# A change to a kernel

A Trainium2 kernel in raw Bass. Each change is traced through the code before it is run; then its result is given, and at the end why.

## The inputs

From the reference program:

~~~python
D_MODEL = 1024
BATCH = 1
SEQ = 256
DEPTH = 2
GRID_W = 64
NA_HEADS = 8
NA_HEAD_DIM = 64
NA_WIDTH = NA_HEADS * NA_HEAD_DIM
NA_WIN_R = 8
NA_WIN_C = 16
DA_HEADS = 4
DA_HEAD_DIM = 64
DA_V_DIM = 2 * DA_HEAD_DIM
DA_WIDTH = DA_HEADS * DA_V_DIM
MIX_WIDTH = NA_WIDTH + DA_WIDTH
IN_COLS = 4 * NA_WIDTH + 4 * DA_WIDTH
Q_BLOCK = 128
T5_BUCKETS = 32
T5_MAX_EXACT = 8
T5_MAX_DIST = 128
NORM_EPS = 1e-6
SUBLN_EPS = 1e-5
N_A_LAYERS = DEPTH // 2
N_B_LAYERS = DEPTH - N_A_LAYERS
POOL_WINDOWS = (2, 4, 8, 16)
N_POOL_GROUPS = len(POOL_WINDOWS)
POOL_GROUP = D_MODEL // N_POOL_GROUPS
HEAD_DIM = 128
N_HEADS = D_MODEL // HEAD_DIM
MOBA_BLOCK = 256
MOBA_TOPK = 3
Q_CHUNK = 64
D_FF = ((8 * D_MODEL // 3 + 255) // 256) * 256
ROPE_THETA = 10000.0
EPS = 1e-6
N_SUBLAYERS = 3
N_MOD = 3 * N_SUBLAYERS
MACARON_WEIGHT = 0.5
_drawn_inputs = setup_inputs
def setup_inputs(seed=0):
    out = dict(first_inputs(seed))
    for name, value in second_inputs(seed + 1).items():
        if name != "x":
            out[name + "_2"] = value
    return out
def setup_inputs(seed=0):
    import zlib
    import numpy as np
    out = dict(_drawn_inputs(seed))
    spreads = {}
    factors = {'norm_g': 5.13,
     'na_rpb': 4.675,
     'subln_g': 8.0,
     'final_g': 4.998,
     'kv_norm_2': 5.571,
     'k_norm_2': 8.0,
     'q_norm_2': 8.0}
    for name, (base, spread) in spreads.items():
        noise = np.random.default_rng([zlib.crc32(name.encode()), seed]).standard_normal(out[name].shape)
        drawn = base * np.exp(spread * noise) if base else spread * noise
        out[name] = __import__('jax').numpy.asarray(drawn.astype(out[name].dtype))
    for name, factor in factors.items():
        out[name] = (out[name] * factor).astype(out[name].dtype)
    return out
~~~

## The kernel

This version passes the check below. Parts that the changes do not touch are left out, as marked.

~~~python
import math
from contextlib import ExitStack
import numpy as np
import concourse.bass as bass
from concourse import mybir
ALU = mybir.AluOpType
ACT = mybir.ActivationFunctionType
AX = mybir.AxisListType
F32 = mybir.dt.float32
F32R = mybir.dt.float32r
P = 128
D = 1024
T = 256
NT = T // P
KC = D // P
DEPTH = 2
# ... lines 17 to 28 stand in the diff
NEG = -1e30
N_VEC = 20
FOLDS = ((0, 1), (2, 3, 4, 5), (6, 7), (8, 9, 10), (11, 12, 13), (14, 15, 16), (17, 18), (19,))
QUAD = 32
QUIET = (("pool", ("up", 0, 1)), ("kv", ("up", 1, 0)))
ADA_RING = 4
# ... lines 35 to 52 left out
IN_GROUPS = (("q", "b"), ("k", "b"), ("v", "b"), ("q", "a"), ("k", "a"), ("v", "a"), ("g", "b"), ("g", "a"))
class Signals:
    def __init__(self, ctx, nc, known):
        self.ctx, self.nc, self.known = ctx, nc, known
        self.sems, self.count, self.seen = {}, {}, {}
    def sem(self, kind):
        if kind not in self.sems:
            self.sems[kind] = self.ctx.enter_context(self.nc.semaphore(kind))
        return self.sems[kind]
    def inc(self, kind, *key):
        self.count[kind] = self.count.get(kind, 0) + 1
        assert (kind, key) not in self.seen, (kind, key)
        self.seen[kind, key] = self.count[kind]
        return self.sem(kind), 1
    def same(self, kind, key, other, other_key):
        self.seen[kind, key] = (other, self.seen[other, other_key])
    def at(self, kind, *key):
        assert not self.known or (kind, key) in self.known, (kind, key)
        value = self.known.get((kind, key), 1)
        if isinstance(value, tuple):
            kind, value = value
        return self.sem(kind), value
# ... lines 75 to 95 left out
        column_groups(("up", layer, i), ffn_in[layer, i],
                      [((g * GC, (g + 1) * GC), (DFF + g * GC, DFF + (g + 1) * GC)) for g in range(NG)])
        row_pairs(("down", layer, i), ffn_out[layer, i])
    for layer in range(DEPTH):
# ... lines 100 to 127 left out
def program(nc, known, x_in, w_in, w_out, ffn_in, ffn_out, pool_w, w_kv, w_q, w_o, ada_w, kv_ada_w,
# ... lines 129 to 134 left out
    HALF_SLOTS = KC // 2
# ... lines 136 to 138 left out
    for layer in range(DEPTH):
# ... lines 140 to 167 left out
        for layer in range(DEPTH):
# ... lines 169 to 174 left out
    with ExitStack() as ctx:
        S = Signals(ctx, nc, known.get("signals", {}))
        job_bank, acc_bank = Banks(known.get("jobs", {})), Banks(known.get("accs", {}))
        def sb(name, shape, dt=F32, where=None):
# ... lines 179 to 192 left out
        ident = sb("ident", [P, P])
# ... lines 194 to 200 left out
        stat = sb("stat", [P, 64])
# ... lines 202 to 209 left out
        ffn_act = hn[:, 1, :].rearrange("p (r t c) -> p r t c", r=2, t=NT)
        with ExitStack() as one:
            qT = {b: sb(f"q{b}T", [P, 4, T], where=one) for b in "ab"}
            kT = {b: sb(f"k{b}T", [P, 4, T], where=one) for b in "ab"}
            vv = {b: sb(f"v{b}", [P, NT, 512], where=one) for b in "ab"}
            gg = {b: sb(f"g{b}", [P, NT, 512], where=one) for b in "ab"}
            lg1 = sb("lg1", [P, 2, NT, T], where=one)
            pr1 = sb("pr1", [P, 4, NT, T], where=one)
            pT1 = sb("pT1", [P, 2, NT, T], where=one)
            bias1 = sb("bias1", [P, BIASES, NT, T], where=one)
# ... lines 220 to 243 left out
        raw_in = [ctx.enter_context(nc.semaphore(f"raw_in{i}")) for i in range(RAW)]
        ada_in = [ctx.enter_context(nc.semaphore(f"ada_in{i}")) for i in range(ADA_RING)]
        bias_in = [ctx.enter_context(nc.semaphore(f"bias_in{i}")) for i in range(BIASES)]
        x_in_sem = [ctx.enter_context(nc.semaphore(f"x_loaded{t}")) for t in range(NT)]
# ... lines 248 to 251 left out
        row_out = {name: ctx.enter_context(nc.semaphore(f"row_out{i}")) for i, name in enumerate(ROWS)}
        row_in = {name: ctx.enter_context(nc.semaphore(f"row_in{i}")) for i, name in enumerate((*ROWS, "final"))}
        stores = [name for steps in ROW_STORES.values() for name in steps.values()]
        half_in = ctx.enter_context(nc.semaphore("first_half_loaded"))
        first_in = ctx.enter_context(nc.semaphore("first_constants_loaded"))
        const_in = ctx.enter_context(nc.semaphore("constants_loaded"))
        late_in = ctx.enter_context(nc.semaphore("late_constants_loaded"))
        mask_in = ctx.enter_context(nc.semaphore("mask_loaded"))
        out_sem = ctx.enter_context(nc.semaphore("out_stored"))
        first_consts = [(ident[:], identity), (gcols[:], norm_cols)]
        consts = [(bcols[:], ada_b_cols),
# ... lines 263 to 268 stand in the diff
            return stat[:, i:i + n]
        NORMS = {"a0": (0, None), "a1": (1, None), "f00": (3, (0, 1)), "pool": (4, (3, 4)),
                 "f01": (5, (6, 7)), "kv": (9, (9, 10)), "f10": (6, (11, 12)), "moba": (7, (14, 15)),
                 "f11": (8, (17, 18))}
        pool_units = set()
        for layer in range(DEPTH):
# ... lines 275 to 306 left out
        def na_stat(h):
            return 4 + 4 * (h % 4)
# ... lines 309 to 315 left out
        def da_stat(h, m):
            return 20 + 4 * (2 * (h % 2) + m)
# ... lines 318 to 329 left out
        def _(sp):
            sp.dma_start(x[:, 0, :], x_in[0:P, :]).then_inc(x_in_sem[0], 16)
            for u in range(NU):
# ... lines 333 to 335 left out
                into = raw[:, u % RAW, :].rearrange("p (k n) -> p k n", k=parts[0].shape[1])
# ... lines 337 to 350 left out
                for j in ada_at(u - 1):
                    if j >= ADA_RING:
                        sp.wait_ge(*S.at("ada_used", j - ADA_RING))
                    part, pair = divmod(j, HALF_SLOTS)
                    w, col = vec_src[part // 2]
                    col += 512 * (part % 2)
                    rows = w[2 * pair * P:(2 * pair + 2) * P, col:col + 512].rearrange("(k p) n -> p k n", p=P)
# ... lines 358 to 371 left out
        def _(pool):
# ... lines 373 to 400 left out
            def rope_keys(g):
                pool.wait_ge(*S.at("kv_copied", g))
                pool.wait_ge(*S.at("trig_ready"))
                for t in range(NT):
                    src = qk[:, t, g * 512:(g + 1) * 512].rearrange("p (h d) -> p h d", d=DH)
# ... lines 406 to 492 left out
        def _(act):
# ... lines 494 to 518 left out
            def stage_second(name, t, scale, shift, part, kind="xT_done"):
# ... lines 520 to 522 left out
                for k in (2 * part, 2 * part + 1):
                    kk = 4 + k
                    block_ = bank(b)[:, k * P:(k + 1) * P]
                    ins = act.activation(block_, block_, ACT.Identity, scale=scale[:, kk:kk + 1],
                                         bias=shift[:, kk:kk + 1] if shift is not None else 0.0)
# ... lines 528 to 539 left out
            def norm(name, last, front=norm_front):
# ... lines 541 to 552 left out
                stat, scaled = front(name, 1)
# ... lines 554 to 557 left out
            def copy_pT(into, b, width, *key):
                act.wait_ge(*S.at("pT_done", *key))
                act.activation(into, bank(b)[:, 0:width], ACT.Copy).then_inc(*S.inc("pT_ready", *key))
            def row_store(name):
# ... lines 562 to 565 left out
                act.activation(mod_lines[:, i % 2, :], bank(job_bank["row", name])[0:KC, 0:P], ACT.Copy).then_inc(
                    *S.inc("row_copied", name))
                act.wait_ge(*S.at("row_copied", name))
                act.dma_start(row_of[name].rearrange("o (k p) -> (o k) p", p=P), mod_lines[:, i % 2, :]).then_inc(
                    row_out[name], 16)
# ... lines 571 to 587 stand in the diff
            act.activation(ccol[:, 1, 0:1], minus_half[:, 0:1], ACT.Exp).then_inc(*S.inc("tables_loaded"))
            def encoder_work(layer, s):
                for what, i in short_work(layer, s):
                    if what == "da_pT":
# ... lines 592 to 600 stand in the diff
                        if i:
                            act.wait_ge(*S.at("sub_squares", layer, i - 1))
                        act.activation(hn[:, :, 512 + i * P:512 + (i + 1) * P],
                                       bank(b)[:, 0:NT * P].rearrange("p (t c) -> p t c", t=NT), ACT.Copy)
# ... lines 605 to 608 left out
                    elif what == "yT":
                        for part in range(2):
                            stage_second(("y", layer), i, subc[:, layer, :], None, part, "yT_done")
                        high_part(("y", layer), i, 1, "yT_done")
                    elif what == "na_scores":
# ... lines 614 to 626 stand in the diff
                act.activation(w_hi[:, 0, 0:UNIT // 2], raw[:, 0, 0:UNIT // 2], ACT.Copy).then_inc(
                    *S.inc("first_hi_ready"))
                act.wait_ge(raw_in[0], 16)
                act.activation(w_hi[:, 0, UNIT // 2:UNIT], raw[:, 0, UNIT // 2:UNIT], ACT.Copy).then_inc(
# ... lines 631 to 642 left out
                for t in range(NT):
                    act.wait_ge(x_in_sem[t], 16)
                    act.activation(hn[:, t, :], x[:, t, :], ACT.Square, accum_out=st(t)).then_inc(
# ... lines 646 to 648 left out
            for layer in range(DEPTH):
# ... lines 650 to 654 left out
                if layer == 0:
# ... lines 656 to 658 left out
                    act.activation(lamt[:, :, 2:4], lamt[:, :, 0:2], ACT.Exp).then_inc(*S.inc("lambda_exp"))
                    load_bias(0)
                    load_bias(1)
                for s in range(32):
                    for g in range(8):
                        if s == group_end(g):
                            what, kind = IN_GROUPS[g]
# ... lines 666 to 669 left out
                            def evacuate(into, fn=ACT.Copy, at=0, scale=1.0):
                                if layer:
                                    return act.activation(into, ps[:, b:b + 2, :], fn, scale=scale)
                                for t in range(NT):
                                    ins = act.activation(into[:, t, :], bank(b + t), fn, scale=st(at + t))
                                return ins
                            if what in "qk":
                                if g:
# ... lines 678 to 684 stand in the diff
                    if column_fill(s):
                        fill(u0 + column_fill(s))
                if layer == DEPTH - 1:
                    act.dma_start(row[:], final_row.broadcast_to([P, D])).then_inc(row_in["final"], 16)
# ... lines 689 to 695 left out
            def final_front(name, t):
                def stat():
                    final_stat(name, t)
                def scaled():
                    act.wait_ge(*S.at("x_ready", "f00", t))
                    act.wait_ge(*S.at("rsqrt_ready", "f00", t))
                    act.activation(hn[:, t, :], hn[:, t, :], ACT.Copy, scale=st(2 + t)).then_inc(
# ... lines 703 to 706 left out
            def final_stat(name, t):
                act.wait_ge(*S.at("x_ready", "fin", t))
                if t:
                    act.wait_ge(*S.at("squares_ready", "f00", 0))
                act.activation(squares_of_x, x[:, t, :], ACT.Square, accum_out=st(t)).then_inc(
# ... lines 712 to 715 left out
            def copy_kT(s):
                if s in K_T:
                    g = K_T[s]
                    for pair in range(2):
                        act.wait_ge(*S.at("kT_done", g, pair))
                        b = job_bank["kT", g, pair]
                        h0 = 4 * g + 2 * pair
                        act.activation(kvT[:, h0:h0 + 2, :].rearrange("p h c -> p (h c)"), bank(b), ACT.Copy).then_inc(
                            *S.inc("kT_ready", g, pair))
            def ffn(layer, i):
                name = ("up", layer, i)
                u0 = first[name]
                def high_act(g):
                    act.wait_ge(*S.at("actT_done", name, g))
                    b = job_bank["actT", name, g]
                    act.activation(a_hi[:, 2 * g:2 * g + 2, :].rearrange("p k c -> p (k c)"), bank(b),
                                   ACT.Copy).then_inc(*S.inc("a_hi_ready", name, g))
                for s in range(4 * NG):
                    for g in range(NG):
                        if s == group_end(g):
                            act.wait_ge(*S.at("acc_done", name, g, 1))
                            if g:
                                act.wait_ge(*S.at("act_ready", name, g - 1))
                            b = acc_bank[(*name, g)]
                            act.activation(ffn_tanh, ps[:, b:b + 2, 0:GC], ACT.Tanh, scale=0.5).then_inc(
# ... lines 741 to 746 stand in the diff
                        row_store(ROW_STORES[name][s])
                    if name == ("up", 0, 0) and s in (38, 42):
                        row_load(ROW_STORES[name][s - 6], pool_rows[:, (s - 38) // 4, :])
# ... lines 750 to 763 left out
            def pooled_high_half(t, half):
                b = job_bank["mix", t, half]
                act.wait_ge(*S.at("mix_done", t, half))
                act.activation(h_hi[:, 4 * half:4 * half + 4, t * P:(t + 1) * P],
                               bank(b).rearrange("p (k c) -> p k c", k=4), ACT.Copy).then_inc(
# ... lines 769 to 791 left out
            for s in range(16):
# ... lines 793 to 798 left out
                for g in [g for g in range(4) if group_end(g) == s]:
                    act.wait_ge(*S.at("acc_done", "kv", g, 1))
                    b = acc_bank["kv", g]
                    into = (qk if g < 2 else kvv)[:, :, (g % 2) * 512:(g % 2) * 512 + 512]
# ... lines 803 to 829 left out
            def mb_exps(t, c, heads=range(4)):
                rs = mb_stat(t, c)
# ... lines 832 to 885 left out
        def _(dve):
# ... lines 887 to 935 left out
            def ada(j):
                part, pair = divmod(j, HALF_SLOTS)
                dve.wait_ge(ada_in[j % ADA_RING], 16 * (j // ADA_RING + 1))
                acc = bank(ADA_BANK)
                for i in range(2):
                    k = 2 * pair + i
                    src, c = ada_raw[:, j % ADA_RING, i, :], ccol[:, 2, k:k + 1]
# ... lines 943 to 945 left out
                    into = ada_acc[:] if k == KC - 1 else acc
# ... lines 947 to 991 left out
            def stage_first(name, t, scale, shift, kind="xT_done"):
                b = job_bank[kind, name, t, 0]
                dve.wait_ge(*S.at(kind, name, t, 0))
                both = bank(b).rearrange("p (k c) -> p k c", k=4)
# ... lines 996 to 1045 left out
            def first_norm():
# ... lines 1047 to 1070 left out
                dve.tensor_scalar(st(0, NT), st(0, NT), 1.0 / D, EPS, ALU.mult, ALU.add).then_inc(
                    *S.inc("mean_ready", "a0"))
                lows(4)
                dve.wait_ge(*S.at("rsqrt_ready", "a0"))
                dve.tensor_scalar(st(2, NT), st(0, NT), 0.5, None, ALU.mult).then_inc(*S.inc("half_root_ready"))
# ... lines 1076 to 1088 stand in the diff
                for layer in range(DEPTH):
                    link(dve.tensor_tensor(lamr[:, layer, 0:4:2, :], lamr[:, layer, 0:4:2, :],
                                           lamr[:, layer, 1:4:2, :], ALU.mult))
                for layer in range(DEPTH):
                    ins = dve.tensor_reduce(lamt[:, layer, 0:2], lamr[:, layer, 0:4:2, :], AX.X, ALU.add)
# ... lines 1094 to 1109 left out
            def rotary_factors():
                for t in range(NT):
                    dve.wait_ge(*S.at("x_ready", "f01", t))
# ... lines 1113 to 1144 left out
            def encoder_work(layer, s):
                for what, h in short_work(layer, s):
                    if what == "ada_reduce":
                        reduce_vectors(h)
                    elif what == "qkT":
                        q_or_k, kind = IN_GROUPS[h]
                        into = (qT if q_or_k == "q" else kT)[kind]
# ... lines 1152 to 1160 stand in the diff
                            bias_wait(n)
                            if h:
# ... lines 1163 to 1169 stand in the diff
                        for m in range(2):
                            if h:
# ... lines 1172 to 1178 stand in the diff
                        dve.wait_ge(*S.at("exp_ready", "da", layer, h, 0))
                        dve.wait_ge(*S.at("exp_ready", "da", layer, h, 1))
                        link(dve.reciprocal(st(r1, 2), st(r1, 2)))
                        link(dve.scalar_tensor_tensor(out=st(r1, 2), in0=st(r1, 2), scalar=lamt[:, layer, 4:5],
                                                      in1=st(r0, 2), op0=ALU.mult, op1=ALU.mult))
# ... lines 1184 to 1187 left out
                        dve.reciprocal(st(52 + NT * h, NT), st(r0, NT)).then_inc(*S.inc("diff_ready", layer, h))
                    elif what == "na_out":
                        r = stat[:, na_stat(2 * h):na_stat(2 * h) + 8].rearrange("p (j c) -> p c j", c=4)[:, 0:NT, :]
                        dve.wait_ge(*S.at("exp_ready", "na", layer, 2 * h + 1))
                        link(dve.reciprocal(r, r))
                        dve.wait_ge(*S.at("out_done", "na", layer, h))
                        b = job_bank["out", "na", layer, h]
                        pair = hn[:, :, h * 2 * DH_NA:(h + 1) * 2 * DH_NA].rearrange("p t (j d) -> p t j d", j=2)
                        dve.tensor_tensor(pair, bank(b)[:, 0:NT * P].rearrange("p (t j d) -> p t j d", t=NT, j=2),
                                          r.unsqueeze(3).broadcast_to([P, NT, 2, DH_NA]), ALU.mult).then_inc(
                            *S.inc("y_ready", "na", layer, h))
                    elif what == "sub_mean":
                        dve.wait_ge(*S.at("sub_squares", layer, HEADS_DA - 1))
                        dve.tensor_scalar(st(44, NT * HEADS_DA), st(44, NT * HEADS_DA), 1.0 / DV_DA, SUB_EPS,
                                          ALU.mult, ALU.add).then_inc(*S.inc("mean_ready", "sub", layer))
# ... lines 1203 to 1257 left out
                dve.tensor_scalar(x[:, t, :], hn[:, t, :], st(t), None, ALU.mult).then_inc(*S.inc("x_ready", "f00", t))
            def ffn(layer, i):
# ... lines 1260 to 1268 left out
                def gate(g):
# ... lines 1270 to 1275 left out
                    dve.tensor_tensor(ffn_act[:, g % 2], ps[:, b:b + 2, GC:2 * GC], ffn_gate, ALU.mult).then_inc(
# ... lines 1277 to 1296 left out
                d = first["down", layer, i]
                fill(d + 2)
                low_act(NG - 1)
# ... lines 1300 to 1305 stand in the diff
            def gate01(t):
                dve.wait_ge(*S.at("acc_done", ("pool",), t))
                both = bank(acc_bank[("pool",), t], 2)
                dve.wait_ge(row_in["pool"], 16)
                dve.tensor_tensor(both, both, pool_gate, ALU.mult).then_inc(*S.inc("gated01", t))
            def add01(t):
                dve.wait_ge(*S.at("gated01", t))
                dve.tensor_tensor(x[:, t, :], bank(acc_bank[("pool",), t], 2), x[:, t, :], ALU.add).then_inc(
                    *S.inc("x_ready", "f01", t))
            def modulate_half(t, half):
# ... lines 1316 to 1322 left out
                dve.tensor_tensor(hn[:, t, c], hn[:, t, c], pool_rows[:, 1, c], ALU.add).then_inc(
# ... lines 1324 to 1361 left out
            def rope_views(t, c):
                src = bank(acc_bank["q", c] + t).rearrange("p (h d) -> p h d", d=DH)
# ... lines 1364 to 1422 left out
            def mb_logits(t, c, heads=range(4)):
                rs = mb_stat(t, c)
# ... lines 1425 to 1440 left out
            def mb_out(t, c):
                rs = mb_stat(t, c)
# ... lines 1443 to 1503 left out
        def _(pe):
            uses, last_job = [], {b: None for b in JOB_BANKS}
            def job(kind, key, freed):
                b = next(iter(last_job))
                before = last_job.pop(b)
                if before:
                    pe.wait_ge(*S.at(*before))
                last_job[b] = freed
                job_bank[(kind, *key)] = b
                return b
# ... lines 1514 to 1619 left out
            def transpose_half(name, t, half, event, waits=()):
                lhs_wait(waits)
                b = job(event, (name, t, half), ("h_lo_ready", name, t, half))
                src = {"f01": x_hat01, "a0": x}.get(name, hn)
# ... lines 1624 to 1632 left out
            def mix_part(half, to, of):
# ... lines 1634 to 1640 left out
                if of == to:
                    ins.then_inc(*S.inc("mix_done", to, half))
# ... lines 1643 to 1653 left out
            def encoder_work(layer, s):
                for what, h in short_work(layer, s):
                    if what == "ada":
                        fold_sums(h)
                    elif what == "qkT":
                        pe.wait_ge(*S.at("qk_staged", layer, h))
                        for pair in range(2):
                            b = job("qkT", (layer, h, pair), ("qkT_half" if pair == 0 else "qkT_ready", layer, h))
                            for c in range(2):
                                for t in range(NT):
                                    col = (2 * pair + c) * P
# ... lines 1665 to 1710 stand in the diff
                        pe.wait_ge(*S.at("v_ready", layer, "b"))
                        pe.wait_ge(*S.at("pT_ready", *key))
                        b = job("out", key, ("sub_squares", layer, h))
                        for t in range(NT):
                            for c in range(NT):
                                ins = pe.matmul(bank(b)[:, t * P:(t + 1) * P], pT1[:, h % 2, c, t * P:(t + 1) * P],
# ... lines 1717 to 1727 left out
            for layer in range(DEPTH):
# ... lines 1729 to 1739 left out
                def freed(g):
                    what, kind = IN_GROUPS[g]
# ... lines 1742 to 1759 left out
            def keys_T(s):
                if s in K_T:
# ... lines 1762 to 1764 left out
                    for pair in range(2):
                        b = job("kT", (g, pair), ("kT_ready", g, pair))
                        for c in range(2):
                            for t in range(NT):
                                col = g * 512 + (2 * pair + c) * P
                                ins = pe.transpose(bank(b)[:, c * T + t * P:c * T + (t + 1) * P],
                                                   rot[:, t, col:col + P], ident[:])
                        ins.then_inc(*S.inc("kT_done", g, pair))
            def ffn(layer, i, norm_name, gate_vec, after_name):
                name, down = ("up", layer, i), ("down", layer, i)
                def actT(g):
                    pe.wait_ge(*S.at("act_ready", name, g))
# ... lines 1777 to 1784 stand in the diff
                    b = job("row", (row_name,), ("row_copied", row_name))
                    pe.transpose(bank(b)[0:KC, 0:P], mods[:, ROWS[row_name], :], ident[:]).then_inc(
                        *S.inc("row_turned", row_name))
# ... lines 1788 to 1914 left out
            o_half(2, 1)
            del last_job[ADA_BANK]
            norm_T("f11", 0)
# ... lines 1918 to 1923 stand in the diff
    start = np.clip(c - WIN_C // 2, 0, GRID_W - WIN_C)
    dr = r[None, :] - r[:, None] + WIN_R - 1
    dc = c[None, :] - c[:, None] + WIN_C - 1
    inside = (c[None, :] >= start[:, None]) & (c[None, :] < start[:, None] + WIN_C)
    assert rows <= WIN_R
    return dr, np.clip(dc, 0, 2 * WIN_C - 2), inside
def t5_index():
    rel = np.arange(T)[None, :] - np.arange(T)[:, None]
    a = np.abs(rel)
    af = np.maximum(a, 1).astype(np.float32)
    large = 8 + (np.log(af / np.float32(8)) / np.float32(math.log(128 / 8)) * np.float32(8)).astype(np.int32)
    return np.where(rel > 0, 16, 0) + np.where(a < 8, a, np.minimum(large, 15))
# ... lines 1936 to 1944 left out
def kernel(**inputs):
    import concourse.bacc as bacc
    from concourse.bass_utils import run_bass_kernel_spmd
    def get(name):
        return np.ascontiguousarray(np.asarray(inputs[name]))
    def cols(a):
        return np.moveaxis(a.reshape(*a.shape[:-1], KC, P), -1, 0)
    def tiles(a):
# ... lines 1953 to 1964 stand in the diff
        "norm_cols": cols(np.concatenate([get("norm_g"), get("final_g")[None], get("norm_g_2").reshape(6, D),
# ... lines 1966 to 1973 stand in the diff
        "qk_rows": np.broadcast_to(np.stack([get("q_norm_2")[0], get("k_norm_2")]), (P, 2, DH)),
        "pool_cols": cols(get("pool_scale_2")[0]),
        "rope": tiles(np.stack([np.cos(angle), np.sin(angle)]).astype(f32).transpose(1, 0, 2).reshape(T, DH))
        .reshape(P, NT, 2, DH // 2),
        "causal": np.concatenate([np.where(np.arange(n)[None, :] <= np.arange(P)[:, None] + n - P, f32(0), f32(NEG))
                                  for n in (P, T)], axis=1).astype(f32),
# ... lines 1980 to 1993 left out
~~~

## The check

Each version is built for the chip and then run in the instruction-level simulator with its race detector on. The run must end, and the outputs must be finite and agree with the reference within bounds. A version can fail by a data race, a semaphore race, a deadlock, NaN or inf, wrong values, a read of memory that it has not written, or a refusal by the build. The simulator fills memory that was never written with NaN and refuses most reads of bytes that still belong to an earlier tile.

## Change 1, to the kernel above

~~~diff
--- before.py
+++ after.py
@@ -17,12 +17,15 @@
 HEADS_NA, DH_NA = 8, 64
 HEADS_DA, DV_DA = 4, 128
 GRID_W, WIN_R, WIN_C = 64, 8, 16
+GRID_R = T // GRID_W
+QB = 64
 DFF = 2816
 GC = 256
 NG = DFF // GC
 NH, DH = 8, 128
 UNIT = 2048
 LOW_PIECE = 512
+X_AWAY, X_BACK = 13, 25
 RAW, RING = 6, 4
 BIASES = 2
 EPS, SUB_EPS = 1e-6, 1e-5
@@ -263,6 +266,17 @@
                   (ccol[:, 0, :], c_cols), (subc[:], sub_cols), (poolc[:], pool_cols),
                   (lamr[:], lam_rows), (qk_norm[:], qk_rows), (trig[:], rope)]
         N_FIRST, N_CONST = 16 * len(first_consts), 16 * len(consts)
+        x_rows = nc.dram_tensor("x_rows", (T, D), F32, kind="Internal").ap()
+        x_away = ctx.enter_context(nc.semaphore("x_away"))
+        x_back = ctx.enter_context(nc.semaphore("x_back"))
+        def grid_row(r):
+            return x[r % 2 * GRID_W:(r % 2 + 1) * GRID_W, r // 2, :]
+        k_mix = kT["b"]
+        v_mix = qT["b"].rearrange("p k c -> p (k c)").rearrange("p (m c) -> p m c", m=2)
+        K_NEAR = [(kT["a"], 0), (k_mix, 0), (k_mix, P), (kT["a"], P)]
+        V_NEAR = [vv["a"][:, 0, :], v_mix[:, 0, :], v_mix[:, 1, :], vv["a"][:, 1, :]]
+        def near_bias(i):
+            return bias1[:, i % BIASES].rearrange("p t k -> p (t k)")[:, 0:NT * P].rearrange("p (t k) -> p t k", t=NT)
         def bank(b, n=1):
             return ps[:, b:b + n, :].rearrange("p b c -> p (b c)")
         def st(i, n=1):
@@ -571,17 +585,17 @@
             def row_load(name, into=row):
                 act.wait_ge(row_out[name], 16)
                 act.dma_start(into[:], row_of[name].broadcast_to([P, D])).then_inc(row_in[name], 16)
-            def exps(s, w, rs, *key):
+            def exps(s, w, rs, n, *key):
                 for t in range(NT):
-                    ins = act.activation(pr1[:, w, t, :], lg1[:, s, t, :], ACT.Exp, bias=st(rs + 2 + t), scale=-1.0,
+                    ins = act.activation(pr1[:, w, t, 0:n], lg1[:, s, t, 0:n], ACT.Exp, bias=st(rs + 2 + t), scale=-1.0,
                                          accum_out=st(rs + t))
                 ins.then_inc(*S.inc("exp_ready", *key))
             def load_bias(i):
                 if i >= len(heads_one):
                     return
                 layer, kind, h = heads_one[i]
-                act.dma_start(bias1[:, i % BIASES], na_bias[layer, h] if kind == "na" else t5_bias[h]).then_inc(
-                    bias_in[i % BIASES], 16)
+                into, src = (near_bias(i), na_bias[layer, h]) if kind == "na" else (bias1[:, i % BIASES], t5_bias[h])
+                act.dma_start(into, src).then_inc(bias_in[i % BIASES], 16)
             for into, src in first_consts:
                 act.dma_start(into, src).then_inc(first_in, 16)
             act.wait_ge(*S.at("minus_half_ready"))
@@ -592,9 +606,8 @@
                         key = ("da", layer, i)
                         copy_pT(pT1[:, i % 2].rearrange("p k q -> p (k q)"), job_bank[("pT", *key)], 512, *key)
                     elif what == "na_pT":
-                        for h in (2 * i, 2 * i + 1):
-                            key = ("na", layer, h)
-                            copy_pT(pT1[:, h % 2].rearrange("p k q -> p (k q)"), job_bank[("pT", *key)], 512, *key)
+                        key = ("na", layer, i)
+                        copy_pT(pT1[:, i % 2].rearrange("p k q -> p (k q)"), job_bank[("pT", *key)], 512, *key)
                     elif what == "da_out":
                         act.wait_ge(*S.at("out_done", "da", layer, i))
                         b = job_bank["out", "da", layer, i]
@@ -614,13 +627,13 @@
                         for h in (2 * i, 2 * i + 1):
                             act.wait_ge(*S.at("row_max_ready", "na", layer, h))
                             load_bias(heads_one.index((layer, "na", h)) + BIASES)
-                            exps(h % 2, h % 4, na_stat(h), "na", layer, h)
+                            exps(h % 2, h % 4, na_stat(h), P, "na", layer, h)
                     elif what == "da_scores":
                         for m in range(2):
                             act.wait_ge(*S.at("row_max_ready", "da", layer, i, m))
                             if m:
                                 load_bias(heads_one.index((layer, "da", i)) + BIASES)
-                            exps(m, 2 * (i % 2) + m, da_stat(i, m), "da", layer, i, m)
+                            exps(m, 2 * (i % 2) + m, da_stat(i, m), T, "da", layer, i, m)
             def first_norm():
                 scale, _ = norm_cols_of("a0")
                 act.wait_ge(half_in, 16)
@@ -678,7 +691,18 @@
                                     act.wait_ge(*S.at("qkT_done", layer, {1: 0, 3: 1, 4: 3}[g], 1))
                                 evacuate(qk_stage).then_inc(*S.inc("qk_staged", layer, g))
                             elif what == "v":
-                                evacuate(vv[kind][:]).then_inc(*S.inc("v_ready", layer, kind))
+                                def mix_v(m, t, rows=slice(0, P)):
+                                    return act.activation(v_mix[rows, m, :], bank(b + t)[rows], ACT.Copy,
+                                                          scale=1.0 if layer else stat[rows, t:t + 1])
+                                if kind == "a":
+                                    mix_v(0, 0)
+                                    mix_v(1, 1).then_inc(*S.inc("v_mixed", layer))
+                                ins = evacuate(vv[kind][:])
+                                if kind == "a":
+                                    act.wait_ge(*S.at("v_mixed", layer))
+                                    mix_v(0, 1, slice(0, 32))
+                                    ins = mix_v(1, 0, slice(96, P))
+                                ins.then_inc(*S.inc("v_ready", layer, kind))
                             else:
                                 evacuate(gg[kind][:], ACT.Tanh, 2, 0.5).then_inc(*S.inc("gate_tanh", layer, kind))
                     encoder_work(layer, s)
@@ -741,6 +765,15 @@
                                 *S.inc("tanh_ready", name, g))
                     if s in ACT_T:
                         high_act(ACT_T[s])
+                    if name == ("up", 0, 0) and s == X_AWAY:
+                        for t in range(NT):
+                            act.wait_ge(*S.at("x_ready", "f00", t))
+                            act.dma_start(x_rows[t * P:(t + 1) * P, :], x[:, t, :]).then_inc(x_away, 16)
+                    if name == ("up", 0, 0) and s == X_BACK:
+                        act.wait_ge(x_away, 16 * NT)
+                        for r in range(GRID_R):
+                            act.dma_start(grid_row(r), x_rows.rearrange("(c r) d -> r c d", r=GRID_R)[r]).then_inc(
+                                x_back, 16)
                     if name == ("up", 1, 0):
                         copy_kT(s + 16)
                     if s in ROW_STORES[name]:
@@ -1076,13 +1109,12 @@
                 fill(3)
             def bias_wait(i):
                 dve.wait_ge(bias_in[i % BIASES], 16 * (i // BIASES + 1))
-            def logits(s, rs, i, *key):
-                b = job_bank[("scores", *key)]
+            def logits(s, rs, bias, *key):
+                b, n = job_bank[("scores", *key)], bias.shape[-1]
                 dve.wait_ge(*S.at("scores_done", *key))
                 for t in range(NT):
-                    ins = dve.tensor_tensor_reduce(lg1[:, s, t, :], bank(b)[:, t * T:(t + 1) * T],
-                                                   bias1[:, i % BIASES, t, :], -1.0, 3.0e38, ALU.add, ALU.min,
-                                                   st(rs + 2 + t))
+                    ins = dve.tensor_tensor_reduce(lg1[:, s, t, 0:n], bank(b)[:, t * n:(t + 1) * n], bias[:, t, :], -1.0,
+                                                   3.0e38, ALU.add, ALU.min, st(rs + 2 + t))
                 ins.then_inc(*S.inc("row_max_ready", *key))
             def constants():
                 dve.wait_ge(const_in, N_CONST)
@@ -1152,9 +1184,14 @@
                         for pair in range(2):
                             dve.wait_ge(*S.at("qkT_done", layer, h, pair))
                             b = job_bank["qkT", layer, h, pair]
-                            dve.tensor_scalar(into[:, 2 * pair:2 * pair + 2, :].rearrange("p k c -> p (k c)"), bank(b),
-                                              DH_NA ** -0.5 if q_or_k == "q" else 1.0, None, ALU.mult).then_inc(
-                                *S.inc("qkT_half" if pair == 0 else "qkT_ready", layer, h))
+                            ins = dve.tensor_scalar(into[:, 2 * pair:2 * pair + 2, :].rearrange("p k c -> p (k c)"),
+                                                    bank(b), DH_NA ** -0.5 if q_or_k == "q" else 1.0, None, ALU.mult)
+                            if (q_or_k, kind) == ("k", "a"):
+                                mixed, both = k_mix[:, 2 * pair:2 * pair + 2, :], bank(b).rearrange("p (k c) -> p k c", k=2)
+                                for to, n, at in ((32, 192, 32), (0, 32, P), (P + 96, 32, 96)):
+                                    ins = dve.tensor_scalar(mixed[:, :, to:to + n], both[:, :, at:at + n], 1.0, None,
+                                                            ALU.mult)
+                            ins.then_inc(*S.inc("qkT_half" if pair == 0 else "qkT_ready", layer, h))
                     elif what == "na_scores":
                         for head in (2 * h, 2 * h + 1):
                             n = heads_one.index((layer, "na", head))
@@ -1163,7 +1200,7 @@
                                 dve.wait_ge(*S.at("exp_ready", "na", layer, head - 2))
                             else:
                                 dve.wait_ge(*S.at("exp_ready", "da", layer, HEADS_DA - 1, head))
-                            logits(head % 2, na_stat(head), n, "na", layer, head)
+                            logits(head % 2, na_stat(head), near_bias(n), "na", layer, head)
                     elif what == "da_scores":
                         n = heads_one.index((layer, "da", h))
                         bias_wait(n)
@@ -1172,7 +1209,7 @@
                                 dve.wait_ge(*S.at("exp_ready", "da", layer, h - 1, m))
                             elif layer:
                                 dve.wait_ge(*S.at("exp_ready", "na", layer - 1, HEADS_NA - 2 + m))
-                            logits(m, da_stat(h, m), n, "da", layer, h, m)
+                            logits(m, da_stat(h, m), bias1[:, n % BIASES], "da", layer, h, m)
                     elif what == "diff":
                         w = 2 * (h % 2)
                         r0, r1 = da_stat(h, 0), da_stat(h, 1)
@@ -1300,6 +1337,7 @@
                 fill(d + NG - 1)
             norm("f00", first["up", 0, 0] - 1, final_update)
             ffn(0, 0)
+            dve.wait_ge(x_back, 16 * GRID_R)
             update = add_update(("down", 0, 0), "pool", ("down", 0, 0))
             assert vec_end[4] <= first["down", 0, 0] + 6 and vec_end[7] <= first["pool"] - 1
             u = first["pool"]
@@ -1665,46 +1703,65 @@
                                     ins = pe.transpose(bank(b)[:, c * T + t * P:c * T + (t + 1) * P],
                                                        qk_stage[:, t, col:col + P], ident[:])
                             ins.then_inc(*S.inc("qkT_done", layer, h, pair))
-                    elif what in ("na_scores", "da_scores"):
-                        kind = "a" if what == "na_scores" else "b"
+                    elif what == "da_scores":
                         if h == 0:
-                            pe.wait_ge(*S.at("qkT_ready", layer, 4 if kind == "a" else 1))
-                        keys = [("na", layer, 2 * h + j) if kind == "a" else ("da", layer, h, j) for j in range(2)]
+                            pe.wait_ge(*S.at("qkT_ready", layer, 1))
+                        keys = [("da", layer, h, j) for j in range(2)]
                         b = [job("scores", key, ("row_max_ready", *key)) for key in keys]
                         for t in range(NT):
                             for j in range(2):
                                 rows = slice(j * DH_NA, (j + 1) * DH_NA)
                                 ins = pe.matmul(bank(b[j])[:, t * T:(t + 1) * T],
-                                                qT[kind][rows, h, t * P:(t + 1) * P], kT[kind][rows, h, :],
+                                                qT["b"][rows, h, t * P:(t + 1) * P], kT["b"][rows, h, :],
                                                 start=True, stop=True)
                                 if t == NT - 1:
                                     ins.then_inc(*S.inc("scores_done", *keys[j]))
-                    elif what in ("na_pT", "da_pT"):
-                        for i in range(2 if what == "na_pT" else 1):
-                            if what == "na_pT":
-                                key, w = ("na", layer, 2 * h + i), (2 * h + i) % 4
-                                pe.wait_ge(*S.at("exp_ready", *key))
-                            else:
-                                key, w = ("da", layer, h), 2 * (h % 2)
-                                pe.wait_ge(*S.at("diff_ready", layer, h))
-                            b = job("pT", key, ("pT_ready", *key))
+                    elif what == "na_scores":
+                        if h % 2 == 0:
+                            pe.wait_ge(*S.at("qkT_ready" if h else "qkT_half", layer, 4))
+                        keys = [("na", layer, 2 * h + j) for j in range(2)]
+                        b = [job("scores", key, ("row_max_ready", *key)) for key in keys]
+                        for t in range(NT):
+                            for e in range(2):
+                                keys_of, at = K_NEAR[2 * t + e]
+                                for j in range(2):
+                                    rows = slice(j * DH_NA, (j + 1) * DH_NA)
+                                    ins = pe.matmul(bank(b[j])[e * QB:(e + 1) * QB, t * P:(t + 1) * P],
+                                                    qT["a"][rows, h, t * P + e * QB:t * P + (e + 1) * QB],
+                                                    keys_of[rows, h, at:at + P], start=True, stop=True)
+                                    if t == NT - 1 and e:
+                                        ins.then_inc(*S.inc("scores_done", *keys[j]))
+                    elif what == "da_pT":
+                        key, w = ("da", layer, h), 2 * (h % 2)
+                        pe.wait_ge(*S.at("diff_ready", layer, h))
+                        b = job("pT", key, ("pT_ready", *key))
+                        for t in range(NT):
+                            for c in range(NT):
+                                ins = pe.transpose(bank(b)[:, c * T + t * P:c * T + (t + 1) * P],
+                                                   pr1[:, w, t, c * P:(c + 1) * P], ident[:])
+                        ins.then_inc(*S.inc("pT_done", *key))
+                    elif what == "na_pT":
+                        key = ("na", layer, h)
+                        b = job("pT", key, ("pT_ready", *key))
+                        for j in range(2):
+                            pe.wait_ge(*S.at("exp_ready", "na", layer, 2 * h + j))
                             for t in range(NT):
-                                for c in range(NT):
-                                    ins = pe.transpose(bank(b)[:, c * T + t * P:c * T + (t + 1) * P],
-                                                       pr1[:, w, t, c * P:(c + 1) * P], ident[:])
-                            ins.then_inc(*S.inc("pT_done", *key))
+                                ins = pe.transpose(bank(b)[:, j * T + t * P:j * T + (t + 1) * P],
+                                                   pr1[:, (2 * h + j) % 4, t, 0:P], ident[:])
+                        ins.then_inc(*S.inc("pT_done", *key))
                     elif what == "na_out":
                         pe.wait_ge(*S.at("v_ready", layer, "a"))
                         b = job("out", ("na", layer, h), ("y_ready", "na", layer, h))
+                        pe.wait_ge(*S.at("pT_ready", "na", layer, h))
                         for j in range(2):
                             head = 2 * h + j
-                            pe.wait_ge(*S.at("pT_ready", "na", layer, head))
                             for t in range(NT):
                                 at = t * P + j * DH_NA
-                                for c in range(NT):
-                                    ins = pe.matmul(bank(b)[:, at:at + DH_NA], pT1[:, j, c, t * P:(t + 1) * P],
-                                                    vv["a"][:, c, head * DH_NA:(head + 1) * DH_NA], start=(c == 0),
-                                                    stop=(c == NT - 1))
+                                for e in range(2):
+                                    ins = pe.matmul(bank(b)[e * QB:(e + 1) * QB, at:at + DH_NA],
+                                                    pT1[:, h % 2, j, t * P + e * QB:t * P + (e + 1) * QB],
+                                                    V_NEAR[2 * t + e][:, head * DH_NA:(head + 1) * DH_NA], start=True,
+                                                    stop=True)
                         ins.then_inc(*S.inc("out_done", "na", layer, h))
                     elif what == "da_out":
                         key = ("da", layer, h)
@@ -1777,8 +1834,13 @@
                     b = job("actT", (name, g), ("a_lo_ready", name, g))
                     for t in range(NT):
                         for c in range(2):
-                            ins = pe.transpose(bank(b)[:, c * T + t * P:c * T + (t + 1) * P],
-                                               ffn_act[:, g % 2, t, c * P:(c + 1) * P], ident[:])
+                            into, turn = bank(b)[:, c * T + t * P:c * T + (t + 1) * P], ident[:]
+                            if name == ("up", 0, 0):
+                                n = P // GRID_R
+                                by_row = bank(b)[:, c * T:(c + 1) * T].rearrange("p (r q) -> p r q", r=GRID_R)
+                                into = by_row[:, :, t * n:(t + 1) * n]
+                                turn = ident.rearrange("p (c r) -> p r c", r=GRID_R)
+                            ins = pe.transpose(into, ffn_act[:, g % 2, t, c * P:(c + 1) * P], turn)
                     ins.then_inc(*S.inc("actT_done", name, g))
                 def turn_row(row_name):
                     pe.wait_ge(*S.at("mod_ready", ROWS[row_name]))
@@ -1918,6 +1980,12 @@
             o_half(3, 1)
             ffn(1, 1, "f11", 19, "end")
         return {"signals": S.seen, "jobs": job_bank.given, "accs": acc_bank.given}
+def by_columns():
+    c, r = np.divmod(np.arange(T), GRID_R)
+    return r * GRID_W + c
+def slot_keys():
+    s = np.arange(P)
+    return np.stack([s, s + P * (s < 32), s + P * (s < 96), s + P])
 def dense_bias_index():
     rows = T // GRID_W
     r, c = np.divmod(np.arange(T), GRID_W)
@@ -1953,12 +2021,15 @@
         return np.moveaxis(a.reshape(*a.shape[:-2], NT, P, a.shape[-1]), -3, -2)
     dr, dc, inside = dense_bias_index()
     f32 = np.float32
+    order, slots = by_columns(), slot_keys()
+    near = (order[:, None], order[slots[np.arange(T) // QB]])
+    assert inside[near].sum() == inside.sum()
     ada_b = get("ada_b_2").reshape(DEPTH, 9, D)
     inv = (10000.0 ** (-np.arange(0, DH, 2, dtype=np.float64) / DH)).astype(f32)
     angle = (np.arange(T, dtype=f32)[:, None] * inv[None, :]).astype(np.float64)
     lam = np.stack([get(f"lambda_{n}") for n in ("q1", "k1", "q2", "k2")], axis=1)
     arrays = {
-        "x_in": get("x").reshape(T, D),
+        "x_in": get("x").reshape(T, D)[order],
         "w_in": get("w_in"), "w_out": get("w_out"), "ffn_in": get("ffn_w_in_2"), "ffn_out": get("ffn_w_out_2"),
         "pool_w": get("pool_w_2"), "w_kv": get("w_kv_2"), "w_q": get("w_q_2"), "w_o": get("w_o_2"),
         "ada_w": get("ada_w_2"), "kv_ada_w": get("kv_ada_w_2"),
@@ -1966,8 +2037,8 @@
                                           get("kv_norm_2")[None]])),
         "ada_b_cols": cols(np.concatenate([ada_b[0], get("kv_ada_b_2").reshape(2, D), ada_b[1]])),
         "c_cols": cols(get("c_2")[0]),
-        "na_bias": tiles(np.where(inside, get("na_rpb")[:, :, dr, dc], f32(NEG)).astype(f32)),
-        "t5_bias": tiles(np.moveaxis(get("t5_table")[t5_index()], -1, 0)),
+        "na_bias": tiles(np.where(inside[near], get("na_rpb")[:, :, dr[near], dc[near]], f32(NEG)).astype(f32)),
+        "t5_bias": tiles(np.moveaxis(get("t5_table")[t5_index()[order[:, None], order[None, :]]], -1, 0)),
         "lam_rows": np.broadcast_to(lam, (P, *lam.shape)),
         "sub_cols": np.concatenate([np.ones((P, DEPTH, 4), f32),
                                     np.broadcast_to(get("subln_g").T[:, :, None], (P, DEPTH, 4))], axis=2),
~~~

### Trace

1. Hunks in order.
 - Constants `GRID_R = 4`, `QB = 64`, `X_AWAY, X_BACK = 13, 25`.
 - New DRAM `x_rows` and semaphores `x_away`, `x_back`. `k_mix` aliases `kT["b"]`, `v_mix` aliases `qT["b"]`; `near_bias` is a narrow view of `bias1`.
 - ACT: `exps` takes a width, `load_bias` picks a view, one `copy_pT` per pair, `mix_v` copies, and x goes to DRAM and back.
 - DVE: `logits` takes a bias view, group 4 also writes `k_mix`, and there is a wait on `x_back`.
 - PE: near scores by 64-query blocks, paired `na_pT`, single-matmul `na_out`, permuted `actT` for `("up", 0, 0)`.
 - Host: token order by columns, gathered biases.

2. Token order and windows. Token i is column i//4, row i%4. Block 0 (columns 0-15) starts windows at 0..7, so needs columns 0..22; keys 0..127 are columns 0..31. Block 1 (16-31) needs columns 8..38; slots `s + P * (s < 32)` are tokens 32..159, columns 8..39. Block 2 (32-47) needs 24..54; its slots are tokens 96..223, columns 24..55. Block 3 needs 40..63 and gets 32..63. The host assert on `inside[near].sum()` therefore holds.

3. Does `k_mix` hold those slots? `(32, 192, 32)` puts tokens 32..223 at 32..223; `(0, 32, P)` puts 128..159 at 0..31; `(P + 96, 32, 96)` puts 96..127 at 224..255. Columns 0..127 are block 1's slots, and 128..255 hold 128..223 then 96..127, block 2's slots. The writes are disjoint and the increment sits on the last, so the bank is freed after every read.

4. Does `na_scores` wait for enough? h=0 waits `qkT_half` of group 4, covering chunks 0 and 1 for h=0,1. h=2 waits `qkT_ready`, covering 2 and 3. `qT["a"]` comes from group 3, earlier on the DVE, whose queue is strict FIFO. Closed.

5. Is `kT["b"]` dead when DVE writes `k_mix`? Its readers are `da_scores`. DVE first waits `qkT_done` of group 4, and matmuls complete in program order, so every `da_scores` placed earlier on PE is finished. The body of `short_work` is left out, so whether `da_scores` 3 precedes group 4's transposes cannot be read here. In layer 1, qkT groups 0 and 1 overwrite both aliases after `qkT_done`, behind layer 0's `na_out` if PE keeps layer order, as its layer loop suggests.

6. `v_mix`: `qT["b"]` is [P, 4, 256], so 1024 elements split into 2 x 512. `mix_v(0, 0)` writes tokens 0..127 and `mix_v(1, 1)` tokens 128..255; after `v_mixed`, rows 0..31 of part 0 take tokens 128..159 and rows 96..127 of part 1 take tokens 96..127. These are block 1's and 2's slots. The same-engine overwrite is covered by `act.wait_ge(*S.at("v_mixed", layer))`; FIFO order lets the second increment stand for both. Partition starts 0 and 96 with 32 rows stay on the same lanes. In layer 0 the scale `stat[rows, t:t+1]` matches `st(at + t)` with at=0. `v_ready` is on the last copy. The overwriting of `qT["b"]` against `da_scores` again rests on unseen order, group 5's accumulation being later still than group 4's.

7. Scores in PSUM. Output partitions `e * QB` are 0 or 64, a column tile matching M=64. Operand rows are 0 or 64, row tile j, and row tile j writes only `b[j]`, so two row tiles do not meet in a bank. `start=True` clears bits only in the written quadrants and nothing accumulates. Columns t*128..t*128+127 agree with `logits` at n=128: `bank(b)[:, t * n:(t + 1) * n]`. All four (t, e) areas are written before `scores_done`, on the last matmul of each j.

8. Bias. `near_bias(i)` is the first 256 of 512 elements viewed [P, 2, 128]. The host array after `tiles` has [P, 2, 128] per head, so the DMA shapes match. The reload still follows `row_max_ready` of the head that read the slot. How DRAM shapes are declared is left out.

9. `na_pT` and `na_out`. Each head turns two 128x128 blocks at `j * T + t * P`, filling 512 columns. `copy_pT` gives `pT1[:, h % 2, j, t*128+q]`, which `na_out` reads. One wait on `exp_ready` per head and one on `pT_ready` per pair replace the old ones. Could slot h%2 be overwritten early? The old code filled both slots for every pair, so its order had to place pair h-1's output before pair h's turn; alternating slots is looser. Output column `t * P + j * DH_NA` matches DVE's `(t j d)` view. K=128 with `start=True, stop=True` replaces a two-step sum, and the 128 gathered keys include every one inside the window; masked columns have exponent zero.

10. x through DRAM. ACT at s=13 waits both `x_ready` "f00" marks, stores two tiles, and at s=25 waits 32, so both stores have landed before the four loads. `grid_row(r)` is partitions (r%2)*64.. of tile r//2, which is natural token r*64+c; `"(c r) d -> r c d"` selects token c*4+r. Each load is [64, 1024]. Does something read the old x meanwhile? The printed `final_front` scales `hn`, and `transpose_half` uses `hn` for "f00", so the norm does not need x after that mark. DVE waits `x_back` 64 = 16*4 before `add_update`, so the residual sees complete rows. ACT's wait depends only on its own DMAs, so no cycle forms.

11. `actT` permutation. For t, `into` is [P, 4, 32], columns r*64 + 32t + q. `turn` is [P, 4, 32] with column (r, q) = identity column 4q+r. With out = in.T @ identity, as the Trainium skill gives it on its TensorE page, feature f at (r, q) gets token 4q+r of the tile, which is column 32t+q, row r: natural place r*64+32t+q. The two tiles fill 64 columns of each row. The fp32 output avoids the two-slot pairing of narrow transposes. A permuted identity remains a matmul; whether the builder accepts a three-dimensional identity and output is not shown. So the down product is natural, agreeing with step 10 and with later rope and pooling.

12. The dense bias is permuted on both axes by `order`, so differential attention keeps its values. Other encoder work is per token.

13. Forecast: no printed line yields a fault, so a pass is expected. The riskiest access is the write of `k_mix` over `kT["b"]`; it is closed by `dve.wait_ge(*S.at("qkT_done", layer, h, pair))` with PE's in-order completion, given the unseen step order. The permuted transpose is second.

Verdict before the run: it passes the check (chance of passing: 73 in 100).

### Result

The version passed the check. It also gave the right result on a Trainium2 chip.

## Why change 1 passed

A near version failed with a data race:

~~~text
RaceCondition: Single-core race (core 0)
WRITE(qbT) without proper synchronization with prior op WRITE(qbT) which is Activation instruction #83, but this WRITE is only synchronized with Activation instructions through #69.
Prior Instruction I-1548 : ACT Activation out=[dt.float32@qbT_set:[[1024, 128], [1, 512]]] in=[dt.float32@ps_set+1024:[[4096, 128], [1, 512]], 0, dt.float32@stat_set:[[64, 128], [1, 1]], 0] func=ActivationFunctionType.Copy 
Current Instruction I-1550 : ACT Activation out=[dt.float32@qbT_set:[[1024, 32], [1, 512]]] in=[dt.float32@ps_set+1536:[[4096, 32], [1, 512]], 0, dt.float32@stat_set+1:[[64, 32], [1, 1]], 0] func=ActivationFunctionType.Copy 
~~~

From that version to this one:

~~~diff
--- before.py
+++ after.py
@@ -692,10 +692,15 @@
                                 evacuate(qk_stage).then_inc(*S.inc("qk_staged", layer, g))
                             elif what == "v":
+                                def mix_v(m, t, rows=slice(0, P)):
+                                    return act.activation(v_mix[rows, m, :], bank(b + t)[rows], ACT.Copy,
+                                                          scale=1.0 if layer else stat[rows, t:t + 1])
+                                if kind == "a":
+                                    mix_v(0, 0)
+                                    mix_v(1, 1).then_inc(*S.inc("v_mixed", layer))
                                 ins = evacuate(vv[kind][:])
                                 if kind == "a":
-                                    for m, t, rows in ((0, 0, slice(0, P)), (1, 1, slice(0, P)), (0, 1, slice(0, 32)),
-                                                       (1, 0, slice(96, P))):
-                                        ins = act.activation(v_mix[rows, m, :], bank(b + t)[rows], ACT.Copy,
-                                                             scale=1.0 if layer else stat[rows, t:t + 1])
+                                    act.wait_ge(*S.at("v_mixed", layer))
+                                    mix_v(0, 1, slice(0, 32))
+                                    ins = mix_v(1, 0, slice(96, P))
                                 ins.then_inc(*S.inc("v_ready", layer, kind))
                             else:
~~~

The place most easily broken is the building of `v_mix` over `qT["b"]`. For kind "a", ACT writes full tiles with `mix_v(0, 0)` and `mix_v(1, 1)`, then overwrites rows 0..31 of part 0 with `mix_v(0, 1, slice(0, 32))` and rows 96..127 of part 1 with `mix_v(1, 0, slice(96, P))`. These are write-after-write pairs on one engine.

The near version issued all four copies with no wait. Its message names the pair: I-1548 writes `[[1024, 128], [1, 512]]` of `qbT`, and I-1550 writes `[[1024, 32], [1, 512]]` over it, "only synchronized with Activation instructions through #69" while the earlier write is #83. So the checker does not accept program order on ACT as ordering two overlapping writes; that rule comes from the message.

Here `mix_v(1, 1).then_inc(*S.inc("v_mixed", layer))` and `act.wait_ge(*S.at("v_mixed", layer))` stand between the pairs. The increment is on the second full copy only, and the run accepts it for the first as well. The `evacuate(vv[kind][:])` placed between them writes another buffer.

The same need in `k_mix` does not arise: its three column ranges, 32..223, 0..31 and 224..255, are disjoint.

The trace in hindsight. The forecast was right. Step 6 decided it: it found the overlapping ACT copies and quoted the wait on `v_mixed` that closes them. Step 13 ranked `k_mix` over `kT["b"]` as the riskiest access instead; the near version's run shows the `v_mix` overwrite breaking once its wait is gone. Steps 5 and 6 rested on the left-out `short_work` order, step 8 on DRAM shapes whose declarations are left out, and step 9 inferred `pT1` slot safety from the old order. The pass settles these for the simulator's check, along with step 11's doubt about the three-dimensional identity and output, which the build accepted; the chip run also gave the right values.

To carry over. When a change assembles a buffer by copying whole tiles and then overwriting some rows from the same engine, check that a semaphore increment on the last full copy is waited on before the overlapping copy; the race checker here did not take ACT's program order as enough.
